# A change to a kernel

A Trainium2 kernel in raw Bass. Each change is traced through the code before it is run; then its result is given, and at the end why.

## The inputs

From the reference program:

~~~python
D_MODEL = 1024
BATCH = 1
SEQ = 256
DEPTH = 2
DEC_BATCH = 8
DEC_SEQ = 8
PAST_LEN = 1024
PAGE_SIZE = 128
F32 = jnp.float32
RMS_EPS = 1e-6
CONV_WIDTH = 4
SSD_HEADS = 8
SSD_HEAD_DIM = 64
SSD_INNER = SSD_HEADS * SSD_HEAD_DIM
SSD_GROUPS = 2
SSD_STATE = 64
SSD_CONV_DIM = SSD_INNER + 2 * SSD_GROUPS * SSD_STATE
SSD_CHUNK = 64
HG_HEADS = 4
HG_KEY = 128
HG_VAL = 128
HG_INNER = HG_HEADS * HG_VAL
HG_CHUNK = 16
MLA_HEADS = 8
MLA_Q_LORA = 256
MLA_KV_LORA = 256
MLA_NOPE = 64
MLA_ROPE = 32
MLA_V = 64
MLA_INNER = MLA_HEADS * MLA_V
ROPE_THETA = 10000.0
Q_BLOCK = 128
LRU_WIDTH = 512
LRU_BLOCKS = 8
LRU_BLOCK_DIM = LRU_WIDTH // LRU_BLOCKS
LRU_C = 8.0
N_BRANCH = 4
BRANCH_WIDTH = 512
IN_SIZES = (SSD_INNER, SSD_CONV_DIM, SSD_HEADS,
            HG_HEADS * HG_KEY, HG_HEADS * HG_KEY, HG_INNER, HG_INNER,
            MLA_Q_LORA, MLA_KV_LORA, MLA_ROPE,
            LRU_WIDTH, LRU_WIDTH,
            N_BRANCH * D_MODEL)
D_IN = sum(IN_SIZES)
MOE_GROUPS = 4
~~~

The reference program's inputs, by name, type and shape:

~~~text
x_prompt: float32 [1, 256, 1024]
x_sample: float32 [8, 8, 1024]
c_prompt: float32 [1, 1024]
c_sample: float32 [8, 1024]
cache_kv_latent: float32 [2, 80, 128, 256]
cache_k_rope: float32 [2, 80, 128, 32]
state_ssm: float32 [2, 8, 8, 64, 64]
state_ssm_conv: float32 [2, 8, 3, 768]
state_hgrn: float32 [2, 8, 4, 128, 128]
state_lru: float32 [2, 8, 512]
state_lru_conv: float32 [2, 8, 3, 512]
page_table: int32 [8, 8]
norm1_g: float32 [2, 1024]
norm2_g: float32 [2, 1024]
w_mod: float32 [2, 1024, 6144]
b_mod: float32 [2, 6144]
w_in: float32 [2, 1024, 9000]
ssd_conv_w: float32 [2, 4, 768]
ssd_conv_b: float32 [2, 768]
ssd_dt_bias: float32 [2, 8]
ssd_a_log: float32 [2, 8]
ssd_d: float32 [2, 8]
ssd_norm_g: float32 [2, 512]
hg_lb_raw: float32 [2, 512]
hg_norm_g: float32 [2, 128]
mla_q_norm_g: float32 [2, 256]
mla_w_uq: float32 [2, 256, 768]
mla_kv_norm_g: float32 [2, 256]
mla_w_ukv: float32 [2, 256, 1024]
lru_conv_w: float32 [2, 4, 512]
lru_conv_b: float32 [2, 512]
lru_w_r: float32 [2, 8, 64, 64]
lru_b_r: float32 [2, 512]
lru_w_i: float32 [2, 8, 64, 64]
lru_b_i: float32 [2, 512]
lru_a: float32 [2, 512]
w_branch: float32 [2, 4, 512, 1024]
w_out: float32 [2, 1024, 1024]
moe_w_grp: float32 [2, 1024, 4]
moe_b_grp: float32 [2, 4]
moe_w_rt: float32 [2, 1024, 32]
moe_b_rt: float32 [2, 32]
moe_w_gate: float32 [2, 32, 1024, 256]
moe_w_up: float32 [2, 32, 1024, 256]
moe_w_down: float32 [2, 32, 256, 1024]
final_norm_g: float32 [1024]
~~~

## The kernel

This version passes the check below. Parts that the changes do not touch are left out, as marked.

~~~python
from contextlib import ExitStack
import concourse.bass as bass
import numpy as np
from concourse import mybir
ALU = mybir.AluOpType
ACT = mybir.ActivationFunctionType
AX = mybir.AxisListType
F32 = mybir.dt.float32
I32 = mybir.dt.int32
U32 = mybir.dt.uint32
P = 128
DEPTH, D, SEQ, NB, TS = 2, 1024, 256, 8, 8
NSAMP = NB * TS
T = SEQ + NSAMP
KD = D // P
NREQ = 1 + NB
PAST, PAGE = 1024, 128
NPAGE = PAST // PAGE
KEY_ROW = 256 + 32
EPS = 1e-6
NH, HD, NST = 8, 64, 64
HG_LEVELS = (2, 4, 8, 16, 32, 64, 128, 256)
MH, NOPE, ROPE = 8, 64, 32
ATT_SCALE = float((NOPE + ROPE) ** -0.5)
# ... lines 25 to 30 stand in the diff
XBC0, LX0, HF0, Z0, HQ0, HI0, HG0, QD0, KVD0, LY0, GL0 = 0, 6, 10, 14, 18, 22, 26, 30, 32, 34, 38
NPROJ = 70
NDENSE = 40
SUM = 6
C_N1, C_N2, C_BMOD, C_CW, C_CB, C_SSDN, C_HG0, C_HG1, C_SEL, C_HGN, C_QN, C_KVN, C_BR, C_BI, C_LA, C_DSK, C_DTB, C_ALOG = (
    0, 8, 16, 64, 104, 114, 118, 122, 126, 127, 128, 130, 132, 136, 140, 144, 148, 149)
NCOLS = 150
class Chain:
    def __init__(self, sem):
        self.sem, self.n = sem, 0
    def link(self, eng, ins):
        self.n += 1
        ins.then_inc(self.sem, 1)
        eng.wait_ge(self.sem, self.n)
# ... lines 45 to 55 left out
    return K.nc.scalar.activation(out, total, ACT.Sqrt, bias=K.eps[:, 0:1], scale=1.0 / n)
def prompt(ap):
    return ap[:, :, 0:SEQ]
def sample(ap):
    return ap[:, :, SEQ:T].rearrange("p k (b t) -> p k b t", t=TS)
def mod_product(K, pe, bank, silu_c, panel, first, last):
    for q in range(4):
        mm = pe.matmul(K.ps[32 * q:32 * q + NREQ, bank, :], silu_c, panel[:, q * 512:(q + 1) * 512], start=first, stop=last)
# ... lines 64 to 66 left out
def mod_rows(K, dst, bank, part):
    for q in range(4):
        ins = K.nc.vector.tensor_copy(dst[32 * q:32 * q + NREQ, part, :], K.ps[32 * q:32 * q + NREQ, bank, :])
    return ins
def mod_rows_on_scalar(K, dst, bank):
    for q in range(4):
        ins = K.nc.scalar.copy(dst[32 * q:32 * q + NREQ, 0, :], K.ps[32 * q:32 * q + NREQ, bank, :])
# ... lines 74 to 76 left out
        mm = pe.transpose(K.ps[:, bank, m * P:(m + 1) * P], rows[:, part, m * P:(m + 1) * P], K.ident[:, :])
    return mm
def mod_add_bias(K, bank, i):
    return K.nc.vector.tensor_tensor(
        K.mod[:, 16 * i:16 * i + 16, :].rearrange("p (q m) r -> p q m r", q=4),
        K.ps[:, bank, :].rearrange("p (m q r) -> p q m r", m=4, q=4)[:, :, :, 0:NREQ],
        K.cols[:, C_BMOD + 16 * i:C_BMOD + 16 * i + 16].rearrange("p (q m) -> p q m", q=4).unsqueeze(3
                                                                 ).to_broadcast([P, 4, 4, NREQ]), ALU.add)
def norm_gain(K, n, c):
# ... lines 86 to 96 stand in the diff
    def __init__(self, K, l, win):
        self.K, self.l, self.win, self.done, self.copied, self.loaded = K, l, win, 0, 0, IN_SLOTS
    def load_tile(self, sp, i):
        n = self.FIRST + i
        sp.dma_start(self.win[:, n % IN_SLOTS], self.K.d["w_in"][self.l, n:n + 1].rearrange("o p k n -> p (o k) n")
# ... lines 102 to 108 stand in the diff
            sp.wait_ge(self.K.lsem("fl_done"), self.loaded - IN_SLOTS + 1)
            self.load_tile(sp, self.loaded)
            self.loaded += 1
    def products(self, pe, count):
        K = self.K
        for _ in range(min(count, self.TILES * KD - self.done)):
            i, k = self.done // KD, self.done % KD
            j = (self.FIRST + i) % IN_SLOTS
            if k == 0:
                pe.wait_ge(K.lsem(f"fl_loaded{j}"), 16 * (i // IN_SLOTS + 1))
                if i >= 2:
                    pe.wait_ge(K.lsem(f"fl_copied{i % 2}"), i // 2)
            mm = pe.matmul(K.ps[:, self.BANKS[i % 2], 0:T], self.win[:, j, k, :], K.h[:, k, :], start=(k == 0), stop=(k == KD - 1))
            if k == KD - 1:
                mm.then_inc(K.lsem("fl_done"), 1)
            self.done += 1
# ... lines 125 to 127 left out
    def copy(self, act, count=1):
        K = self.K
        for _ in range(count):
            i = self.copied
            act.wait_ge(K.lsem("fl_done"), i + 1)
            K.nc.scalar.copy(K.proj[:, self.FIRST + i, :], K.ps[:, self.BANKS[i % 2], 0:T]).then_inc(K.lsem(f"fl_copied{i % 2}"), 1)
            self.copied += 1
# ... lines 135 to 137 left out
def keep_warm(K, pe, bank, count):
    for _ in range(count):
        pe.matmul(K.ps[:, bank, 0:T], K.ones[:, :], K.causal[:, 0:T], start=True, stop=True)
def sum_over_partitions(K, pe, out, tiles, start=True):
    for n, tile in enumerate(tiles):
        mm = pe.matmul(out, K.ones[:, :], tile, start=(n == 0), stop=(n == len(tiles) - 1))
    return mm
def normalise_on_scalar(K, act, n, tag, scaled=False):
    s = K.sem
    for k in range(KD):
        if not scaled:
            act.wait_ge(s(tag + "_scaled"), k // 2 + 1)
        K.nc.scalar.activation(K.h[:, k, 0:SEQ], K.h[:, k, 0:SEQ], ACT.Identity, scale=K.gain[:, n, k, 0:1],
                               bias=K.mod[:, 24 * n + k, 0:1]).then_inc(s(tag + "_prompt"), 1)
def normalise_on_vector(K, dve, link, n, tag, rstd=None):
    v, s = K.nc.vector, K.sem
    def scale(i):
        v.tensor_tensor(K.h[:, 2 * i:2 * i + 2, :], K.x[:, 2 * i:2 * i + 2, :],
                        rstd.unsqueeze(1).to_broadcast([P, 2, T]), ALU.mult).then_inc(s(tag + "_scaled"), 1)
# ... lines 157 to 172 left out
def router_norm_stage(K, R, wb):
    nc, s = K.nc, K.sem
    with K.tile("n2_rstd_row", [P, T], F32) as rstd, nc.Block(no_gpsimd_drain=True) as block:
        @block.scalar
        def _(act):
            act.wait_ge(s("n2_added"), 1)
            root_of_mean(K, rstd[:, :], K.ps[:, 0, 0:T], D).then_inc(s("n2_root"), 1)
            normalise_on_scalar(K, act, 1, "n2")
        @block.vector
        def _(dve):
            v, link = nc.vector, lambda ins: K.vc.link(dve, ins)
            dve.wait_ge(s("n2_root"), 1)
            link(v.reciprocal(rstd[:, :], rstd[:, :]))
            normalise_on_vector(K, dve, link, 1, "n2", rstd[:, :])
# ... lines 187 to 206 left out
def final_norm_stage(K):
    nc, s = K.nc, K.sem
    rstd = end_rstd(K)
    with nc.Block(no_gpsimd_drain=True) as block:
        @block.vector
        def _(dve):
            v = nc.vector
            for k in range(KD):
                ins = v.scalar_tensor_tensor(out=K.h[:, k, :], in0=K.x[:, k, :], scalar=K.fin[:, k:k + 1], in1=rstd,
                                             op0=ALU.mult, op1=ALU.mult)
                if k % 4 == 3:
                    ins.then_inc(s("nf_ready"), 1)
        @block.sync
        def _(sp):
            for i in range(2):
# ... lines 222 to 235 stand in the diff
        @block.sync
        def _(sp):
# ... lines 238 to 257 stand in the diff
                             ).then_inc(K.lsem("h_stored"), 16)
        @block.tensor
        def _(pe):
            def late_mod(k):
                for n in range(2):
                    pe.wait_ge(s(f"late_loaded{n}"), k * 16 + 16)
# ... lines 264 to 376 stand in the diff
    act.wait_ge(s("dt_copied"), 1)
    link(a.activation(dtt[:, 0, :], K.dt[:, :], ACT.Identity, bias=K.cols[0:NH, C_DTB:C_DTB + 1]))
    link(a.activation(dtt[:, 1, :], dtt[:, 0, :], ACT.Abs))
# ... lines 380 to 386 stand in the diff
    link(v.tensor_scalar(dtt[:, 2, :], K.dt[:, :], K.acol[:, 0:1], -1.0, ALU.mult, ALU.mult))
    link(v.tensor_tensor_scan(K.acs[0:NH, :], K.keep[0:NH, :], dtt[:, 2, :], 0.0, ALU.mult, ALU.add))
    v.tensor_tensor(dtt[:, 0, 0:SEQ], K.acs[0:NH, SEQ - 1:SEQ].to_broadcast([NH, SEQ]), K.acs[0:NH, 0:SEQ], ALU.subtract)
# ... lines 390 to 436 stand in the diff
            flat[:, 2048:4096].rearrange("p (q b n) -> p q b n", q=4, b=NB))
def ssd_stage(K, l, F):
    nc, s = K.nc, K.sem
    REG = ((0, P, 0, SEQ, 0), (P, P, P, P, SEQ), (SEQ, NSAMP, SEQ, NSAMP, SEQ + P))
    SC = SEQ + P + NSAMP
    ACS_BANKS = (4, 5, 0)
    with ExitStack() as e:
        sb = lambda n, sh: e.enter_context(K.tile("t_" + n, sh, F32))
        xT, bT, rT = sb("ssd_xT", [P, 3, 512]), sb("ssd_bT", [P, 3, P]), sb("ssd_rT", [P, 3, 3, NH])
# ... lines 446 to 448 left out
        E, M = sb("ssd_E", [P, 2, SC]), sb("ssd_M", [P, 4, SC])
        h0T, h0 = ssd_states(K)
        hout = sb("ssd_hout", [P, 4, NREQ, NST])
# ... lines 452 to 457 left out
        block = e.enter_context(nc.Block(no_gpsimd_drain=True))
        XB, BB, CB = K.proj[:, XBC0:XBC0 + 4], K.proj[:, XBC0 + 4], K.proj[:, XBC0 + 5]
        @block.sync
        def _(sp):
            F.load(sp, 6)
            sp.wait_ge(s("ssd_state_used"), 2)
            sp.dma_start(K.d["o_ssm"][l], hout[:, :, :, :]).then_inc(s("ssm_stored"), 16)
            F.load(sp, 2)
            sp.wait_ge(s("ssm_stored"), 16)
        @block.tensor
        def _(pe):
            for r, (s0, n, _, _, _) in enumerate(REG):
# ... lines 470 to 472 left out
                for q, row in enumerate((K.acs[0:NH, :], K.dt, K.wend)):
                    c0 = 3 * P + (r * 3 + q) * NH
# ... lines 475 to 490 left out
            for n in range(2):
                for j in range(4):
                    for g in range(2):
                        half = slice(64 * g, 64 * g + 64)
# ... lines 495 to 528 left out
            for g in range(2):
# ... lines 530 to 532 left out
                for q in range(2):
                    for j in range(2):
                        own, c0 = slice(32 * j, 32 * j + 32), (2 * g + q) * P
# ... lines 536 to 543 left out
        def _(dve):
# ... lines 545 to 558 left out
            dve.sem_inc(s("ssd_tm_read"), 1)
# ... lines 560 to 575 left out
            dve.sem_inc(s("ssd_cbm"), 1)
# ... lines 577 to 632 left out
        def _(act):
            a = nc.scalar
            a.copy(K.acs[32:32 + NH, :], K.acs[0:NH, :]).then_inc(s("acs_twice"), 1)
            a.activation(zs, K.proj[:, Z0:Z0 + 4, :], ACT.Silu).then_inc(s("ssd_zs"), 1)
            act.wait_ge(s("ssd_acspair"), 1)
            a.activation(ep[:, :, :].rearrange("p q t -> p (q t)"), K.ps[:, 3, 0:4 * NSAMP], ACT.Exp).then_inc(s("ssd_ep"), 1)
            act.wait_ge(s("ssd_carried"), 1)
            for g in range(2):
                a.copy(carried[:, g].rearrange("p n c -> p (n c)"), K.ps[:, g, :]).then_inc(s("ssd_carried_copied"), 1)
            F.copy(act)
            for h in range(NH):
                act.wait_ge(s("ssd_seg"), h + 1)
                a.activation(E[:, h % 2, :], E[:, h % 2, :], ACT.Exp).then_inc(s("ssd_E"), 1)
# ... lines 646 to 655 left out
    for r, (s0, n, t0, m, c0) in enumerate(REG):
# ... lines 657 to 660 left out
def hgrn_scores_stage(K, l, G, F):
    nc, s = K.nc, K.sem
    TILES = ((0, P), (P, P), (SEQ, NSAMP))
    with (K.tile("u_hg_D", [P, 3, 4, T], F32) as Dk, K.tile("hg_mask", [P, len(HG_LEVELS) - 1, T], I32) as mask,
# ... lines 665 to 668 left out
        def _(sp):
            sp.dma_start(mask[:, :, :], K.d["k_mask"]).then_inc(s("hg_mask_loaded"), 16)
            F.load(sp, 5)
        def halves(ap, L):
            if L <= TS:
                w = ap.rearrange("p h (n c) -> p (h n) c", c=L)
            else:
                w = ap[:, :, 0:SEQ].rearrange("p h (n c) -> p h n c", c=L)
            if L <= TS:
                return w[:, :, 0:L // 2], w[:, :, L // 2:L], w[:, :, L // 2 - 1:L // 2].to_broadcast([P, 4 * T // L, L // 2])
            return (w[:, :, :, 0:L // 2], w[:, :, :, L // 2:L],
                    w[:, :, :, L // 2 - 1:L // 2].to_broadcast([P, 4, SEQ // L, L // 2]))
# ... lines 681 to 691 left out
        def _(dve):
            v, link = nc.vector, lambda ins: K.vc.link(dve, ins)
            link(v.memset(G.A[:, :, SEQ:T], 0.0))
            def decays(n):
                L = HG_LEVELS[n]
# ... lines 697 to 699 left out
                v.tensor_tensor(d2, b2, ref, ALU.subtract).then_inc(s("hg_seg"), 1)
            def weights(n):
                L = HG_LEVELS[n]
# ... lines 703 to 729 left out
            dve.sem_inc(s("hg_bank_free"), 1)
# ... lines 731 to 738 left out
        def _(act):
            for n, L in enumerate(HG_LEVELS):
                act.wait_ge(s("hg_seg"), n + 1)
                w = Dk[:, n % 3, :, 0:width(L)]
                nc.scalar.activation(w, w, ACT.Exp).then_inc(s("hg_D"), 1)
                if n >= 1:
                    F.copy(act, 2 if n == 1 else n % 2)
        @block.tensor
        def _(pe):
# ... lines 748 to 752 left out
            for n, L in enumerate(HG_LEVELS):
# ... lines 754 to 757 left out
                W = Dk[:, n % 3]
# ... lines 759 to 766 left out
def hgrn_output_stage(K, l, G, F):
    nc, s = K.nc, K.sem
    REG = ((0, P), (P, P), (SEQ, NSAMP))
    with ExitStack() as e:
# ... lines 771 to 777 left out
        block = e.enter_context(nc.Block(no_gpsimd_drain=True))
# ... lines 779 to 795 left out
        def _(dve):
# ... lines 797 to 812 left out
            v.tensor_tensor(kw[:, :, :], kw[:, :, :], G.k[:, :, :], ALU.mult).then_inc(s("hg_kw"), 1)
# ... lines 814 to 818 left out
            for h in range(4):
                if h >= 2:
                    dve.wait_ge(s("hg_state"), h - 1)
                v.tensor_tensor(vm[:, h % 2], vT[0:NSAMP, 2, h].unsqueeze(1).to_broadcast([NSAMP, NB // 2, P]),
                                K.ownb[:, :].unsqueeze(2).to_broadcast([NSAMP, NB // 2, P]), ALU.mult).then_inc(s("hg_vm"), 1)
# ... lines 824 to 838 left out
        def _(act):
# ... lines 840 to 843 left out
            a.activation(be[:, :, :], be[:, :, :], ACT.Exp).then_inc(s("hg_kw_exp"), 1)
            a.activation(K.proj[:, HG0:HG0 + 4, :], K.proj[:, HG0:HG0 + 4, :], ACT.Silu).then_inc(s("hg_silu"), 1)
# ... lines 846 to 862 left out
        def _(pe):
# ... lines 864 to 880 left out
            for h in range(4):
# ... lines 882 to 887 left out
                for b in range(NB):
                    r0, c0 = 32 * (b % 4), P * (b // 4)
# ... lines 890 to 918 left out
def lru_gates_on_scalar(K, act, link, U):
# ... lines 920 to 922 left out
    a.activation(U.soft[:, 1], U.soft[:, 0], ACT.Ln, bias=1.0).then_inc(s("lru_ln"), 1)
    for n in range(8):
        dst, c0, c = (U.r, C_BR, n) if n < 4 else (U.i, C_BI, n - 4)
# ... lines 926 to 928 left out
def lru_decay_on_scalar(K, act, U):
# ... lines 930 to 933 left out
    a.activation(U.r, U.r, ACT.Exp).then_inc(s("lru_a"), 1)
# ... lines 935 to 939 left out
def lru_log_decay(K, dve, link, U):
# ... lines 941 to 946 left out
    v.tensor_tensor(U.r, U.r, U.soft[:, 3].unsqueeze(2).to_broadcast([P, 4, T]), ALU.mult).then_inc(s("lru_loga"), 1)
# ... lines 948 to 982 left out
def mla_project_stage(K, l, A, F):
    nc, s = K.nc, K.sem
    with ExitStack() as e:
# ... lines 986 to 989 left out
        U = Core()
# ... lines 991 to 994 left out
        block = e.enter_context(nc.Block(no_gpsimd_drain=True))
# ... lines 996 to 1171 left out
def mla_prompt_stage(K, l, A, F):
    nc, s = K.nc, K.sem
    flat = K.proj[:, :, :].rearrange("p n t -> p (n t)")
    p_last = flat[:, 0:4 * SEQ].rearrange("p (h k) -> p h k", h=4)
    pT = flat[:, 4 * SEQ:4 * SEQ + 2 * MH * P].rearrange("p (j h q) -> p j h q", j=2, h=MH)
    with (K.tile("pr_stat", [P, 4, 4, 4], F32) as st, K.tile("pr_p", [P, 4, SEQ], F32) as p_first,
# ... lines 1178 to 1202 left out
        def _(sp):
            for g in range(2):
                load_keys(K, sp, l, g, A.pages[0], A.keys)
                load_values(K, sp, l, g, A.pages[0], A.values)
            F.load(sp, 4)
            A.pages[3] = page_numbers(K, sp, 3, slice(0, NPAGE // 2))
        @block.tensor
        def _(pe):
# ... lines 1211 to 1215 left out
            def turn(u):
                n, g, j = TURNS[u]
                pe.wait_ge(s("pr_p"), 2 * n + g + 1)
                if u >= 2:
                    pe.wait_ge(s("pr_pT_copied"), u - 1)
                for h in range(4):
                    mm = pe.transpose(K.ps[:, TURN_BANK[u], h * P:(h + 1) * P], p(n, g)[:, h, j * P:(j + 1) * P], K.ident[:, :])
                mm.then_inc(s("pr_pT"), 1)
# ... lines 1224 to 1281 left out
        def _(act):
            def exp(n, g):
                q = 2 * n + g
                act.wait_ge(s("pr_arg"), q + 1)
                for h in range(4):
                    ins = nc.scalar.activation(p(n, g)[:, h, :], scores(n, g)[:, h, :], ACT.Exp, scale=ATT_SCALE,
                                               bias=st[:, q, 1, h:h + 1], accum_out=st[:, q, 2, h:h + 1])
# ... lines 1289 to 1315 left out
def page_numbers(K, eng, n, columns=slice(0, NPAGE)):
    return [(r, j, eng.value_load(K.table[0:1, (2 * n + r) * NPAGE + j:(2 * n + r) * NPAGE + j + 1],
                                  min_val=0, max_val=K.n_pool - 1))
            for j in range(*columns.indices(NPAGE)) for r in range(2)]
# ... lines 1320 to 1327 left out
def mla_sample_stage(K, l, A, F):
    nc, s = K.nc, K.sem
    NK, PAIRS, HALF = PAST + NSAMP, NB // 2, NPAGE // 2
    PER_HALF = 16 * 2 * HALF
    SCORES, OWN, OUT, TURNED = (1, 0), 2, 3, (4, 5)
    with ExitStack() as e:
# ... lines 1334 to 1342 left out
        block = e.enter_context(nc.Block(no_gpsimd_drain=True))
# ... lines 1344 to 1362 left out
        def _(pe):
# ... lines 1364 to 1382 left out
            def turn(n, g):
                pe.wait_ge(s(f"sa_exp{g}"), n + 1)
                if g == 0:
                    pe.transpose(K.ps[0:NSAMP, OWN, P:2 * P], p[:, PAST:NK], K.ident[:, :])
                for j in range(HALF):
                    mm = pe.transpose(K.ps[:, TURNED[g], j * P:(j + 1) * P], p_half[g][:, j * P:(j + 1) * P], K.ident[:, :])
                mm.then_inc(s("sa_pT"), 1)
# ... lines 1390 to 1492 left out
        def _(sp):
            for n in range(1, MERGE_SLOTS):
                load_merge_panel(K, sp, l, n, wb)
# ... lines 1496 to 1510 left out
        def _(act):
            open_gates(K, 0)
        @block.vector
        def _(dve):
            dve.wait_ge(s("yc_done"), 1)
            nc.vector.tensor_copy(K.proj[:, HF0:HF0 + 4, SEQ:T], K.ps[:, 7, 0:4 * NSAMP].rearrange("p (q t) -> p q t", q=4))
# ... lines 1517 to 1596 left out
        def _(act):
            for n in range(1, 4):
                open_gates(K, n).then_inc(s("mg_gates"), 1)
            act.wait_ge(s("mg_read"), 32)
            nc.scalar.activation(squares[:, 5, 0:1], K.eps[:, 0:1], ACT.Sqrt)
            for m in range(KD):
                act.wait_ge(s("mg_x"), m + 1)
                if m >= 6:
                    act.wait_ge(s("n2_presum"), m - 5)
                nc.scalar.activation(squares[:, m if m < 6 else m - 5, :], K.x[:, m, :], ACT.Square).then_inc(s("n2_sq"), 1)
# ... lines 1607 to 1640 left out
def router_stage(K, l, R):
    nc, s = K.nc, K.sem
    with ExitStack() as e:
        sb = lambda n, sh: e.enter_context(K.tile("t_" + n, sh, F32))
        bias = R.b_router
# ... lines 1646 to 1649 left out
        block = e.enter_context(nc.Block(no_gpsimd_drain=True))
        REG = ((0, P), (P, P), (SEQ, NSAMP))
        @block.sync
        def _(sp):
            if not K.last:
                sp.wait_ge(s("mod_done"), 1)
                for j in range(2, SLOTS):
                    load_down(K, sp, l, slice(j, j + 1), j, R.w_down)
            sp.wait_ge(s("h_tm"), 3)
            load_expert(K, sp, l, slice(SLOTS - 1, SLOTS), SLOTS - 1)
# ... lines 1660 to 1697 left out
        def _(dve):
# ... lines 1699 to 1712 left out
            G, E = L[:, :, 0:4], L[:, :, 4:36].rearrange("p r (g e) -> p r g e", g=4)
# ... lines 1714 to 1779 left out
def experts_stage(K, l, R, turn):
    nc, s = K.nc, K.sem
    PAIRS, QUADS, AHEAD = NEXP // 2, NEXP // 4, SLOTS // 2
    X, LIST, GU, HT, DN = 0, 2, 4, 5, 6
    with ExitStack() as e_:
# ... lines 1785 to 1791 left out
        block = e_.enter_context(nc.Block(no_gpsimd_drain=True))
# ... lines 1793 to 1885 left out
        def _(pe):
            def turn_x(p, half):
# ... lines 1888 to 1890 left out
                for k in range(4):
                    c0 = (4 * half + k) * P
# ... lines 1893 to 1905 left out
            def pick_x(half):
                for k in range(4):
                    c0 = (4 * half + k) * P
# ... lines 1909 to 2141 left out
        def _(sp):
            sp.dma_start(K.silu_c[:, :, :], d["c"]).then_inc(once["c_loaded"], 16)
            sp.dma_start(K.x[:, :, :], d["x"]).then_inc(once["x_loaded"], 16)
            for k in range(KD):
                sp.dma_start(panels[:, k], d["w_mod"][0, 0, k]).then_inc(once[f"panel_loaded{k}"], 16)
            load_first_tiles(K, sp, 0, win)
            for name, dst in (("fin", K.fin), ("table", K.table), *((f"k_{n}", consts[n]) for n in consts if n not in first)):
                sp.dma_start(whole(dst), d[name]).then_inc(K.consts_loaded, 16)
            K.const_count = 16 * (2 + len(consts) - len(first))
        @block.gpsimd
        def _(pool):
            nc.gpsimd.memset(K.krope[:, :], 0.0).then_inc(once["krope_cleared"], 1)
            pool.wait_ge(once["krope_cleared"], 1)
# ... lines 2155 to 2207 left out
def build(nc, d, n_pool):
    K = Core()
    K.nc, K.d, K.n_pool = nc, d, n_pool
    with ExitStack() as ctx:
        def sb(name, shape, dt=F32):
            return ctx.enter_context(nc.sbuf_tensor("s_" + name, shape, dt))
# ... lines 2214 to 2218 left out
        def sem(name):
            if name not in phase_sems:
                phase_sems[name] = spare.pop() if spare else phase[0].enter_context(nc.semaphore(name))
            return phase_sems[name]
# ... lines 2223 to 2230 left out
                def _(sp):
                    for run in runs((*phase_sems.values(), *(layer_sems.values() if layer_too else ()))):
                        sp.sem_clear(run)
# ... lines 2234 to 2239 left out
        K.sem, K.lsem, K.retire = sem, layer_sems.get, retire
        K.tile = lambda name, shape, dt=F32, **where: nc.sbuf_tensor(f"{name}_{K.layer}", shape, dt, **where)
        K.ps = ctx.enter_context(nc.psum_tensor("ps", [P, 8, 512], F32))
        K.x, K.wide = sb("x", [P, KD, T]), sb("proj_and_h", [P, NPROJ + KD, T])
        K.proj, K.h = K.wide[:, 0:NPROJ, :], K.wide[:, NPROJ:NPROJ + KD, :]
        K.krope = sb("krope", [P, T])
        K.cols, K.mod, K.gain = sb("cols", [P, NCOLS]), sb("mod", [P, 48, NREQ]), sb("gain", [P, 2, 8, NREQ])
        K.silu_c, K.fin, K.table = sb("silu_c", [P, KD, NREQ]), sb("fin", [P, KD]), sb("table", [1, NB * NPAGE], I32)
# ... lines 2248 to 2252 left out
        K.ident, K.ones, K.causal, K.keep = (consts[n] for n in ("ident", "ones", "causal", "keep"))
        K.ownb, K.own = (consts[n] for n in ("ownb", "own"))
        K.cos, K.sin, K.sin_turned, K.turn, K.eye = (consts[n] for n in ("cos", "sin", "sin_turned", "turn", "eye"))
        K.row_select, K.eps, K.later, K.iota, K.slot, K.first_slot, K.token = (consts[n] for n in ("row_select", "eps", "later", "iota", "slot", "first_slot", "token"))
        K.consts_loaded = ctx.enter_context(nc.semaphore("consts_loaded"))
# ... lines 2258 to 2268 left out
                def _(sp):
                    for run in runs(once.values()):
                        sp.sem_clear(run)
        for l in range(DEPTH):
# ... lines 2273 to 2315 left out
            with ExitStack() as e:
                R = Core()
# ... lines 2318 to 2361 left out
    half = ROPE // 2
# ... lines 2363 to 2366 left out
    turn = np.zeros((ROPE, ROPE), f)
# ... lines 2368 to 2395 left out
def lay_out(w):
# ... lines 2397 to 2421 left out
    W = A["w_in"]
# ... lines 2423 to 2427 left out
    S = A["state_ssm"]
# ... lines 2429 to 2432 left out
    C, R = A["cache_kv_latent"], A["cache_k_rope"]
# ... lines 2434 to 2438 left out
    uq, half = A["mla_w_uq"].reshape(Lr, 2, P, MH, NOPE + ROPE), ROPE // 2
# ... lines 2440 to 2442 left out
    U = A["mla_w_ukv"].reshape(Lr, 256, MH, 128)
# ... lines 2444 to 2487 left out
~~~

## The check

Each version is built for the chip and then run in the instruction-level simulator with its race detector on. The run must end, and the outputs must be finite and agree with the reference within bounds. A version can fail by a data race, a semaphore race, a deadlock, NaN or inf, wrong values, a read of memory that it has not written, or a refusal by the build. The simulator fills memory that was never written with NaN and refuses most reads of bytes that still belong to an earlier tile.

## Change 1, to the kernel above

~~~diff
--- before.py
+++ after.py
@@ -25,6 +25,7 @@
 NEXP, HID = 32, 256
 CAP, SLOTS = 64, 6
 IN_SLOTS = 4
+PAIR_SLOTS, PAIRS_IN = 4, 20
 MAX_PASS = -(-T // CAP)
 BIG = 1e30
 BEYOND = 65536.0
@@ -86,11 +87,20 @@
     return K.nc.vector.scalar_tensor_tensor(out=K.gain[:, n], in0=K.mod[:, 24 * n + 8:24 * n + 16, :], scalar=1.0,
                                             in1=K.cols[:, c:c + 8].unsqueeze(2).to_broadcast([P, 8, NREQ]),
                                             op0=ALU.add, op1=ALU.mult)
-def load_in_panel(K, sp, l, n, j, win):
-    sp.dma_start(win[:, j], K.d["w_in"][l, n].rearrange("o p k n -> p (o k) n")).then_inc(K.sem(f"in_loaded{j}"), 16)
+def pair_slot(K, win, i):
+    j = i % PAIR_SLOTS
+    if j < 2:
+        return win[:, 2 * j:2 * j + 2]
+    flat = K.proj[:, :, :].rearrange("p n t -> p (n t)")[:, 55 * T + (j - 2) * 2 * D:55 * T + (j - 1) * 2 * D]
+    return flat.rearrange("p (o k c) -> p o k c", o=2, k=KD)
+def load_pair(K, sp, l, i, win):
+    for o in range(2):
+        n = 2 * i + o
+        sp.dma_start(pair_slot(K, win, i)[:, o], K.d["w_in"][l, n:n + 1].rearrange("o p k n -> p (o k) n")
+                     ).then_inc(K.sem(f"in_loaded{i % PAIR_SLOTS}"), 16)
 def load_first_tiles(K, sp, l, win):
-    for j in range(IN_SLOTS):
-        load_in_panel(K, sp, l, slice(j, j + 1), j, win)
+    for i in range(2):
+        load_pair(K, sp, l, i, win)
 class Filler:
     FIRST, TILES = NDENSE, NPROJ - NDENSE
     BANKS = (7, 6)
@@ -102,7 +112,8 @@
                        ).then_inc(self.K.lsem(f"fl_loaded{n % IN_SLOTS}"), 16)
     def load_first(self, sp):
         for i in range(IN_SLOTS):
-            sp.wait_ge(self.K.sem("in_tile_done"), self.FIRST - IN_SLOTS + i + 1)
+            sp.wait_ge(self.K.sem("in_m2"), PAIRS_IN - PAIR_SLOTS + i // 2)
+            sp.wait_ge(self.K.sem("in_s4"), PAIRS_IN - PAIR_SLOTS + i // 2)
             self.load_tile(sp, i)
     def load(self, sp, count):
         for _ in range(min(count, self.TILES - self.loaded)):
@@ -222,14 +233,24 @@
                 sp.wait_ge(s("nf_ready"), i + 1)
                 sp.dma_start(K.d["o_y"][:, 4 * i:4 * i + 4], K.h[:, 4 * i:4 * i + 4, :]).then_inc(s("y_stored"), 16)
             sp.wait_ge(s("y_stored"), 32)
+def turned_sums(K):
+    flat = K.proj[:, :, :].rearrange("p n t -> p (n t)")
+    t = flat[:, 40 * T:48 * T].rearrange("p (q k t) -> p q k t", q=4, k=KD // 2)
+    sums = flat[:, 48 * T:48 * T + 4 * KD // 2 * P].rearrange("p (b q k c) -> p b q k c", b=2, q=2, k=KD // 2)
+    return t, sums
 def projection_stage(K, l, G, win, wmod, F):
     nc, s = K.nc, K.sem
-    BANKS, NCONV = 5, 10
     MOD, SMALL = 5, 7
+    LOW, HIGH, HALF = slice(0, KD // 2), slice(KD // 2, KD), T // 2
     rows, wsm = spare_panel(wmod), wmod[:, 2, 0:KD * (ROPE + NH)].rearrange("p (k c) -> p k c", k=KD)
     dtt = wmod[0:NH, 2, 1024:1024 + 3 * T].rearrange("p (q t) -> p q t", q=3)
+    ht, sums = turned_sums(K)
+    left, right = slice(0, HALF), slice(HALF, T)
+    chain_bank, low_bank, high_bank = (0, 3), (1, 4), (SMALL, 2)
+    chain = lambda i, q: K.ps[:, chain_bank[i % 2], q * HALF:(q + 1) * HALF]
     with (K.tile("conv_in", [P, 10, NB, 3], F32) as cin, K.tile("conv_out", [P, 10, NREQ, 3], F32) as cout,
           K.tile("work", [P, 12 * T], F32) as work, K.tile("hg_lb", [P, 4, 4], F32) as lb,
+          K.tile("in_s4", [P, 2, KD // 2, P], F32) as last_sum, K.tile("in_u3", [P, HALF], F32) as u3,
           nc.Block(no_gpsimd_drain=True) as block):
         xx = work[:, 0:10 * CONV_X].rearrange("p (c x) -> p c x", c=10)
         t = work[:, :].rearrange("p (n h t) -> p n h t", n=3, h=4)
@@ -238,20 +259,28 @@
             if l:
                 load_first_tiles(K, sp, l, win)
             load_late_mod(K, sp, l, slice(0, 1), wmod)
+            for i in (2, 3):
+                load_pair(K, sp, l, i, win)
             for r in range(2):
                 sp.dma_start(K.selhead[32 * r:32 * r + NH, :, :], K.d["k_selhead"]).then_inc(s("sel_loaded"), 16)
             sp.dma_start(K.selpair[:, :, :], K.d["k_selpair"]).then_inc(s("sel_loaded"), 16)
-            for n in range(IN_SLOTS, NDENSE):
-                sp.wait_ge(s("in_tile_done"), n - IN_SLOTS + 1)
-                load_in_panel(K, sp, l, slice(n, n + 1), n % IN_SLOTS, win)
-                k = (n - 3) // IN_SLOTS
-                if n == IN_SLOTS * k + 3 and 1 <= k < KD:
+            for i in range(PAIR_SLOTS, PAIRS_IN):
+                if i == PAIR_SLOTS:
+                    sp.wait_ge(s("in_tile_done"), 2)
+                else:
+                    sp.wait_ge(s("in_m2"), i - PAIR_SLOTS)
+                    sp.wait_ge(s("in_s4"), i - PAIR_SLOTS)
+                load_pair(K, sp, l, i, win)
+                k = i // 2 - 1
+                if i % 2 == 0 and k < KD:
                     sp.wait_ge(s("late_used"), k)
                     load_late_mod(K, sp, l, slice(k, k + 1), wmod)
+            F.load_first(sp)
             h0T, h0 = ssd_states(K)
+            sp.wait_ge(s("in_m2"), PAIRS_IN - 1)
+            sp.wait_ge(s("in_s4"), PAIRS_IN - 1)
             sp.dma_start(h0T, K.d["ssm_T"][l]).then_inc(s("h0T_loaded"), 16)
             sp.dma_start(h0, K.d["ssm_P"][l]).then_inc(s("h0_loaded"), 16)
-            F.load_first(sp)
             if l == 0:
                 zeros = K.krope[P // 2:P, :].unsqueeze(1).to_broadcast([P // 2, 2 * D // 64, T])
                 sp.dma_start(K.d["rows"].rearrange("(p n) c -> p (n c)", p=P // 2).rearrange("p (a t) -> p a t", t=T), zeros
@@ -264,113 +293,233 @@
                 for n in range(2):
                     mm = mod_product(K, pe, MOD + n, K.silu_c[:, k, :], wmod[:, n], k == 0, k == KD - 1)
                 mm.then_inc(s("late_used"), 1)
+            def product(out, weights, values):
+                for k in range(KD // 2):
+                    mm = pe.matmul(out, weights[:, k, :], values[:, k, :], start=(k == 0), stop=(k == KD // 2 - 1))
+                return mm
+            def seven_products(i):
+                pair, old = pair_slot(K, win, i), i - 2
+                low, high = low_bank[i % 2], high_bank[i % 2]
+                pe.wait_ge(s(f"in_loaded{i % PAIR_SLOTS}"), (i // PAIR_SLOTS) * 32 + 32)
+                if i == 2:
+                    pe.wait_ge(s("in_copied"), 1)
+                if old > 0:
+                    pe.wait_ge(s("in_u3"), old)
+                product(chain(i, 0), pair[:, 0, LOW], K.h[:, LOW, left])
+                if i == 1:
+                    pe.wait_ge(s("in_turned"), 4)
+                pe.wait_ge(s("in_s2"), i)
+                product(chain(i, 1), sums[:, i % 2, 1], ht[:, 1])
+                pe.wait_ge(s("in_s3"), i)
+                product(chain(i, 2), pair[:, 1, LOW], ht[:, 2]).then_inc(s("in_m7"), 1)
+                if i == 2:
+                    pe.wait_ge(s("dt_copied"), 1)
+                if old > 0:
+                    pe.wait_ge(s("in_c12"), old)
+                product(K.ps[:, high, right], sums[:, i % 2, 0], ht[:, 0]).then_inc(s("in_m5"), 1)
+                product(K.ps[:, high, left], pair[:, 1, HIGH], ht[:, 3]).then_inc(s("in_m4"), 1)
+                if i == 1:
+                    pe.wait_ge(s("in_copied"), 2)
+                if old > 0:
+                    pe.wait_ge(s("in_c11"), old)
+                product(K.ps[:, low, left], pair[:, 0, HIGH], K.h[:, HIGH, left]).then_inc(s("in_m2"), 1)
+                pe.wait_ge(s("in_s4"), i)
+                product(K.ps[:, low, right], last_sum[:, i % 2], K.h[:, HIGH, right]).then_inc(s("in_m3"), 1)
             if l:
-                keep_warm(K, pe, BANKS - 1, 3)
+                keep_warm(K, pe, high_bank[1], 3)
             else:
-                pe.matmul(K.ps[:, BANKS - 1, 0:T], K.ones[:, :], K.x[:, 0, :], start=True, stop=True)
-            for n in range(NDENSE):
-                j, freed = n % IN_SLOTS, n - BANKS + 1
-                pe.wait_ge(s(f"in_loaded{j}"), (n // IN_SLOTS) * 16 + 16)
-                if 1 <= freed <= NCONV:
-                    pe.wait_ge(s("in_copied"), freed)
-                if freed > NCONV:
-                    pe.wait_ge(s("in_evacuated"), freed - NCONV)
+                pe.matmul(K.ps[:, high_bank[1], 0:T], K.ones[:, :], K.x[:, 0, :], start=True, stop=True)
+            pe.wait_ge(s("in_loaded0"), 32)
+            for n in range(2):
                 for k in range(KD):
                     if n == 0:
                         pe.wait_ge(s("n1_prompt"), k + 1)
                         pe.wait_ge(s("n1_samples"), k // 2 + 1)
-                    mm = pe.matmul(K.ps[:, n % BANKS, 0:T], win[:, j, k, :], K.h[:, k, :], start=(k == 0), stop=(k == KD - 1))
+                    mm = pe.matmul(K.ps[:, 4 * n, 0:T], win[:, n, k, :], K.h[:, k, :], start=(k == 0), stop=(k == KD - 1))
                 mm.then_inc(s("in_tile_done"), 1)
-                if n == NCONV - 1:
-                    pe.wait_ge(s("small_loaded"), 16)
-                    for k in range(KD):
-                        mm = pe.matmul(K.ps[0:ROPE + NH, SMALL, 0:T], wsm[:, k, :], K.h[:, k, :],
-                                       start=(k == 0), stop=(k == KD - 1))
-                    mm.then_inc(s("small_done"), 1)
-                if n % 4 == 3 and n < 4 * KD:
-                    late_mod(n // 4)
-                if n == NDENSE - 2:
+            pe.wait_ge(s("small_loaded"), 16)
+            for k in range(KD):
+                mm = pe.matmul(K.ps[0:ROPE + NH, SMALL, 0:T], wsm[:, k, :], K.h[:, k, :],
+                               start=(k == 0), stop=(k == KD - 1))
+            mm.then_inc(s("small_done"), 1)
+            for i in range(1, PAIRS_IN):
+                seven_products(i)
+                if i % 2 == 1 and i < 2 * KD:
+                    late_mod(i // 2)
+                if i == PAIRS_IN - 2:
                     pe.wait_ge(s("late_rows_copied"), 1)
                     mod_turn(K, pe, rows, 0, MOD)
                     mod_turn(K, pe, rows, 1, MOD + 1).then_inc(s("late_turned"), 1)
+        @block.gpsimd
+        def _(pool):
+            for i in range(1, PAIRS_IN):
+                pair = pair_slot(K, win, i)
+                a11, a21, a22 = pair[:, 0, LOW], pair[:, 1, LOW], pair[:, 1, HIGH]
+                pool.wait_ge(s(f"in_loaded{i % PAIR_SLOTS}"), (i // PAIR_SLOTS) * 32 + 32)
+                if i > 2:
+                    pool.wait_ge(s("in_m5"), i - 2)
+                nc.gpsimd.tensor_tensor(sums[:, i % 2, 0], a21, a22, ALU.add).then_inc(s("in_s1"), 1)
+                pool.wait_ge(s("in_s1"), i)
+                nc.gpsimd.tensor_tensor(a21, a11, a21, ALU.subtract).then_inc(s("in_s3"), 1)
         @block.vector
         def _(dve):
             v, link = nc.vector, lambda ins: K.vc.link(dve, ins)
+            done, work_done = [0], [0]
+            def second_sum(i):
+                dve.wait_ge(s(f"in_loaded{i % PAIR_SLOTS}"), (i // PAIR_SLOTS) * 32 + 32)
+                dve.wait_ge(s("in_s1"), i)
+                if i > 2:
+                    dve.wait_ge(s("in_m5"), i - 2)
+                    dve.wait_ge(s("in_s4"), i - 2)
+                v.tensor_tensor(sums[:, i % 2, 1], sums[:, i % 2, 0], pair_slot(K, win, i)[:, 0, LOW], ALU.subtract
+                                ).then_inc(s("in_s2"), 1)
+            def last_weight_sum(i):
+                dve.wait_ge(s("in_s2"), i)
+                if i > 2:
+                    dve.wait_ge(s("in_m3"), i - 2)
+                v.tensor_tensor(last_sum[:, i % 2], pair_slot(K, win, i)[:, 0, HIGH], sums[:, i % 2, 1], ALU.subtract
+                                ).then_inc(s("in_s4"), 1)
+            def add_products(i):
+                n, low, high = 2 * i, low_bank[i % 2], high_bank[i % 2]
+                halves = lambda ap: ap.rearrange("p (q t) -> p q t", q=2)
+                dve.wait_ge(s("in_m1_copied"), i)
+                dve.wait_ge(s("in_m7"), i)
+                v.tensor_tensor(K.proj[:, n, right], chain(i, 1), K.proj[:, n, left], ALU.add).then_inc(s("in_u2"), 1)
+                dve.wait_ge(s("in_u2"), i)
+                v.tensor_tensor(u3[:, :], chain(i, 2), K.proj[:, n, right], ALU.add).then_inc(s("in_u3"), 1)
+                dve.wait_ge(s("in_u3"), i)
+                dve.wait_ge(s("in_m4"), i)
+                v.tensor_tensor(halves(K.proj[:, n + 1, :]), halves(K.ps[:, high, 0:T]),
+                                u3[:, :].unsqueeze(1).to_broadcast([P, 2, HALF]), ALU.add).then_inc(s("in_c22"), 1)
+                dve.wait_ge(s("in_m3"), i)
+                v.tensor_tensor(K.proj[:, n, :], K.ps[:, low, 0:T], K.proj[:, n, :], ALU.add).then_inc(s("in_c11"), 1)
+                dve.wait_ge(s("in_c11"), i)
+                v.tensor_tensor(K.proj[:, n, right], K.ps[:, high, right], K.proj[:, n, right], ALU.add
+                                ).then_inc(s("in_c12"), 1)
+            def next_pair():
+                i = done[0] = done[0] + 1
+                if i > 1:
+                    add_products(i - 1)
+                if i + 2 < PAIRS_IN:
+                    second_sum(i + 2)
+                if i + 1 < PAIRS_IN:
+                    last_weight_sum(i + 1)
+            def pairs_until(i):
+                while done[0] < i:
+                    next_pair()
+            def step(elements):
+                work_done[0] += elements
+                if work_done[0] >= STEP and done[0] < PAIRS_IN:
+                    work_done[0] = 0
+                    next_pair()
+            def pair_ready(i):
+                pairs_until(i + 1)
+                if i:
+                    for name in ("in_c12", "in_c22"):
+                        dve.wait_ge(s(name), i)
             normalise_on_vector(K, dve, link, 0, "n1", end_rstd(K) if l else None)
-            for n in range(NCONV):
+            second_sum(1)
+            dve.wait_ge(s("n1_prompt"), KD)
+            dve.wait_ge(s("n1_samples"), KD // 2)
+            link(v.tensor_tensor(ht[:, 0], K.h[:, LOW, right], K.h[:, LOW, left], ALU.subtract))
+            dve.sem_inc(s("in_turned"), 1)
+            v.tensor_tensor(ht[:, 1], K.h[:, HIGH, right], ht[:, 0], ALU.subtract).then_inc(s("in_turned"), 1)
+            v.tensor_tensor(ht[:, 2], K.h[:, HIGH, right], K.h[:, LOW, right], ALU.subtract).then_inc(s("in_turned"), 1)
+            dve.wait_ge(s("in_turned"), 3)
+            v.tensor_tensor(ht[:, 3], K.h[:, HIGH, left], ht[:, 1], ALU.subtract).then_inc(s("in_turned"), 1)
+            for n in range(2):
                 dve.wait_ge(s("in_tile_done"), n + 1)
-                v.tensor_copy(K.proj[:, n, :], K.ps[:, n % BANKS, 0:T]).then_inc(s("in_copied"), 1)
+                v.tensor_copy(K.proj[:, n, :], K.ps[:, 4 * n, 0:T]).then_inc(s("in_copied"), 1)
+            last_weight_sum(1)
             dve.wait_ge(K.consts_loaded, K.const_count)
             dve.wait_ge(s("small_done"), 1)
             v.tensor_copy(K.krope[0:ROPE, :], K.ps[0:ROPE, SMALL, 0:T])
             v.tensor_copy(K.dt[:, :], K.ps[ROPE:ROPE + NH, SMALL, 0:T]).then_inc(s("dt_copied"), 1)
+            second_sum(2)
             link(v.memset(rows[:, :, :], 0.0))
-            dve.wait_ge(s("in_copied"), NCONV)
-            conv_on_vector(K, dve, link, xx, cin, cout)
-            dt_on_vector(K, dve, link, dtt)
-            dve.wait_ge(s("in_evacuated"), HF0 + 4 - NCONV)
-            hgrn_gates_on_vector(K, dve, link, G, t, lb)
+            dve.wait_ge(s("in_copied"), 2)
+            conv_on_vector(K, dve, link, xx, cin, cout, pair_ready, step)
+            pairs_until(CONV_END + 1)
+            dt_on_vector(K, dve, link, dtt, step)
+            pair_ready(HF0 // 2 + 1)
+            hgrn_gates_on_vector(K, dve, link, G, t, lb, step, pairs_until)
+            pairs_until(2 * KD + 1)
             dve.wait_ge(s("late_used"), KD)
             mod_rows(K, rows, MOD, 0)
             mod_rows(K, rows, MOD + 1, 1).then_inc(s("late_rows_copied"), 1)
+            pairs_until(PAIRS_IN - 1)
             dve.wait_ge(s("late_turned"), 1)
             mod_add_bias(K, MOD, 1)
             link(mod_add_bias(K, MOD + 1, 2))
             norm_gain(K, 1, C_N2)
+            pairs_until(PAIRS_IN)
         @block.scalar
         def _(act):
             a, link = nc.scalar, lambda ins: K.ac.link(act, ins)
+            taken = [0]
+            def copies_until(i):
+                while taken[0] < min(i, PAIRS_IN - 1):
+                    taken[0] += 1
+                    act.wait_ge(s("in_m7"), taken[0])
+                    a.copy(K.proj[:, 2 * taken[0], left], chain(taken[0], 0)).then_inc(s("in_m1_copied"), 1)
+            def turn(count=1):
+                copies_until(taken[0] + count)
             normalise_on_scalar(K, act, 0, "n1", scaled=(l == 0))
             act.dma_start(wsm[:, :, :], K.d["w_small"][l]).then_inc(s("small_loaded"), 16)
             act.dma_start(cin[:, :, :, :], K.d["conv_state"][l]).then_inc(s("conv_in_loaded"), 16)
-            def evacuate(n0, n1):
-                for n in range(n0, n1):
-                    act.wait_ge(s("in_tile_done"), n + 1)
-                    a.copy(K.proj[:, n, :], K.ps[:, n % BANKS, 0:T]).then_inc(s("in_evacuated"), 1)
-                    if 24 <= n < 24 + NPAGE:
-                        for pair in (1, 2):
-                            K.value_pages[pair] += page_numbers(K, act, pair, slice(n - 24, n - 23))
             K.value_pages = {1: [], 2: []}
             act.wait_ge(K.consts_loaded, K.const_count)
             dt_on_scalar(K, act, link, dtt)
-            evacuate(NCONV, 18)
+            turn()
+            for pair in (1, 2):
+                for n in range(NPAGE):
+                    K.value_pages[pair] += page_numbers(K, act, pair, slice(n, n + 1))
+                    if n % 2:
+                        turn()
+            copies_until(CONV_END)
             act.wait_ge(s("conv_done"), 1)
-            XBC = K.proj[:, XBC0:XBC0 + 6, :]
-            a.activation(XBC, XBC, ACT.Silu)
+            for c in range(0, 6, 2):
+                XBC = K.proj[:, XBC0 + c:XBC0 + c + 2, :]
+                a.activation(XBC, XBC, ACT.Silu)
+            copies_until(CONV_END + 1)
             act.dma_start(K.d["o_conv"][l], cout[:, :, :, :]).then_inc(s("conv_stored"), 16)
             act.wait_ge(s("wend_arg"), 1)
             a.activation(dtt[:, 1, :], dtt[:, 0, :], ACT.Exp).then_inc(s("wend_exp"), 1)
-            evacuate(18, 24)
-            hgrn_gates_on_scalar(K, act, link, G, t, lb)
-            evacuate(24, NDENSE)
+            hgrn_gates_on_scalar(K, act, link, G, t, lb, copies_until)
+            copies_until(PAIRS_IN)
             act.wait_ge(s("conv_stored"), 16)
 TAPS = 4
 SEG = TS + TAPS - 1
 CONV_S0 = TAPS - 1 + SEQ
 CONV_X = CONV_S0 + NB * SEG
-def conv_on_vector(K, dve, link, xx, cin, cout):
+STEP, CONV_END, NUMER_END = 3400, 9, 14
+def conv_on_vector(K, dve, link, xx, cin, cout, pair_ready, step):
     v, s, W = K.nc.vector, K.sem, TAPS - 1
     seg = xx[:, :, CONV_S0:CONV_X].rearrange("p c (b t) -> p c b t", t=SEG)
     v.memset(xx[:, :, 0:W], 0.0)
-    v.tensor_copy(xx[:, :, W:CONV_S0], prompt(K.proj)[:, XBC0:XBC0 + 10, :])
-    for b in range(NB):
-        v.tensor_copy(xx[:, :, CONV_S0 + b * SEG + W:CONV_S0 + (b + 1) * SEG],
-                      K.proj[:, XBC0:XBC0 + 10, SEQ + b * TS:SEQ + (b + 1) * TS])
     dve.wait_ge(s("conv_in_loaded"), 16)
-    link(v.tensor_copy(seg[:, :, :, 0:W], cin[:, :, :, :]))
-    v.tensor_copy(cout[:, :, 0, :], xx[:, :, SEQ:CONV_S0])
-    v.tensor_copy(cout[:, :, 1:NREQ, :], seg[:, :, :, TS:SEG])
-    for w in range(TAPS):
-        for c in range(10):
-            tile = XBC0 + c
-            tap = K.cols[:, C_CW + 4 * c + w:C_CW + 4 * c + w + 1]
-            for y, x in ((K.proj[:, tile, 0:SEQ], xx[:, c, w:w + SEQ]),
-                         (K.proj[:, tile, SEQ:T].rearrange("p (b t) -> p b t", t=TS), seg[:, c, :, w:w + TS])):
-                if w == 0:
-                    ins = v.tensor_scalar(y, x, tap, K.cols[:, C_CB + c:C_CB + c + 1], ALU.mult, ALU.add)
-                else:
-                    ins = v.scalar_tensor_tensor(out=y, in0=x, scalar=tap, in1=y, op0=ALU.mult, op1=ALU.add)
-        link(ins)
+    v.tensor_copy(seg[:, :, :, 0:W], cin[:, :, :, :])
+    for p in range(5):
+        pair_ready(p)
+        c0 = 2 * p
+        both = slice(c0, c0 + 2)
+        v.tensor_copy(xx[:, both, W:CONV_S0], prompt(K.proj)[:, XBC0 + c0:XBC0 + c0 + 2, :])
+        link(v.tensor_copy(seg[:, both, :, W:SEG], sample(K.proj[:, XBC0 + c0:XBC0 + c0 + 2, :])))
+        v.tensor_copy(cout[:, both, 0, :], xx[:, both, SEQ:CONV_S0])
+        v.tensor_copy(cout[:, both, 1:NREQ, :], seg[:, both, :, TS:SEG])
+        step(900)
+        for w in range(TAPS):
+            for c in (c0, c0 + 1):
+                tile = XBC0 + c
+                tap = K.cols[:, C_CW + 4 * c + w:C_CW + 4 * c + w + 1]
+                for y, x in ((K.proj[:, tile, 0:SEQ], xx[:, c, w:w + SEQ]),
+                             (K.proj[:, tile, SEQ:T].rearrange("p (b t) -> p b t", t=TS), seg[:, c, :, w:w + TS])):
+                    if w == 0:
+                        ins = v.tensor_scalar(y, x, tap, K.cols[:, C_CB + c:C_CB + c + 1], ALU.mult, ALU.add)
+                    else:
+                        ins = v.scalar_tensor_tensor(out=y, in0=x, scalar=tap, in1=y, op0=ALU.mult, op1=ALU.add)
+                link(ins)
+                step(620)
     dve.sem_inc(s("conv_done"), 1)
 def dt_on_scalar(K, act, link, dtt):
     a, s = K.nc.scalar, K.sem
@@ -380,7 +529,7 @@
     link(a.activation(K.acol[:, :], K.cols[0:NH, C_ALOG:C_ALOG + 1], ACT.Exp))
     link(a.activation(dtt[:, 1, :], dtt[:, 1, :], ACT.Exp, scale=-1.0))
     a.activation(dtt[:, 2, :], dtt[:, 1, :], ACT.Ln, bias=1.0).then_inc(s("dt_ready"), 1)
-def dt_on_vector(K, dve, link, dtt):
+def dt_on_vector(K, dve, link, dtt, step):
     v, s = K.nc.vector, K.sem
     dve.wait_ge(s("dt_ready"), 1)
     link(v.scalar_tensor_tensor(out=K.dt[:, :], in0=dtt[:, 0, :], scalar=0.0, in1=dtt[:, 2, :], op0=ALU.max, op1=ALU.add))
@@ -390,47 +539,71 @@
     ac = K.acs[0:NH, SEQ:T].rearrange("p (b t) -> p b t", t=TS)
     v.tensor_tensor(dtt[:, 0, SEQ:T].rearrange("p (b t) -> p b t", t=TS),
                     ac[:, :, TS - 1:TS].to_broadcast([NH, NB, TS]), ac, ALU.subtract).then_inc(s("wend_arg"), 1)
+    step(STEP)
     dve.wait_ge(s("wend_exp"), 1)
     v.tensor_tensor(K.wend[:, :], dtt[:, 1, :], K.dt[:, :], ALU.mult)
-def hgrn_gates_on_scalar(K, act, link, G, t, lb):
+def hgrn_gates_on_scalar(K, act, link, G, t, lb, copies_until):
     a, s, x = K.nc.scalar, K.sem, K.proj[:, HF0:HF0 + 4, :]
     act.wait_ge(s("lb_diff"), 1)
     a.activation(lb[:, 3, :], lb[:, 3, :], ACT.Sigmoid).then_inc(s("lb_sig"), 1)
-    a.activation(G.k[:, :, :], x, ACT.Sigmoid, scale=-1.0).then_inc(s("hg_sig"), 1)
-    link(a.activation(t[:, 0], x, ACT.Abs))
-    a.activation(t[:, 0], t[:, 0], ACT.Exp, scale=-1.0).then_inc(s("hg_eabs"), 1)
+    halves = (slice(0, 2), slice(2, 4))
+    copies_until(CONV_END + 2)
+    for half in halves:
+        a.activation(G.k[:, half, :], x[:, half, :], ACT.Sigmoid, scale=-1.0).then_inc(s("hg_sig"), 1)
+    copies_until(CONV_END + 3)
+    for half in halves:
+        ins = a.activation(t[:, 0, half], x[:, half, :], ACT.Abs)
+    link(ins)
+    for half in halves:
+        a.activation(t[:, 0, half], t[:, 0, half], ACT.Exp, scale=-1.0).then_inc(s("hg_eabs"), 1)
     act.wait_ge(s("hg_arg"), 1)
-    a.activation(t[:, 1], t[:, 1], ACT.Exp)
-    a.activation(t[:, 2], t[:, 2], ACT.Exp).then_inc(s("hg_e"), 1)
+    for n in (1, 2):
+        for half in halves:
+            a.activation(t[:, n, half], t[:, n, half], ACT.Exp).then_inc(s("hg_e"), 1)
+    copies_until(NUMER_END)
     act.wait_ge(s("hg_numer"), 1)
-    a.activation(t[:, 1], t[:, 1], ACT.Ln).then_inc(s("hg_ln"), 1)
-    act.wait_ge(s("hg_eabs"), 1)
-    a.activation(t[:, 0], t[:, 0], ACT.Ln, bias=1.0).then_inc(s("hg_ln"), 1)
-def hgrn_gates_on_vector(K, dve, link, G, t, lb):
+    for half in halves:
+        a.activation(t[:, 1, half], t[:, 1, half], ACT.Ln).then_inc(s("hg_ln"), 1)
+    act.wait_ge(s("hg_eabs"), 2)
+    for half in halves:
+        a.activation(t[:, 0, half], t[:, 0, half], ACT.Ln, bias=1.0).then_inc(s("hg_ln"), 1)
+def hgrn_gates_on_vector(K, dve, link, G, t, lb, step, pairs_until):
     v, s, x = K.nc.vector, K.sem, K.proj[:, HF0:HF0 + 4, :]
     bc = lambda c: c.unsqueeze(2).to_broadcast([P, 4, T])
     v.tensor_tensor(lb[:, 3, :], K.cols[:, C_HG1:C_HG1 + 4], K.cols[:, C_HG0:C_HG0 + 4], ALU.subtract
                     ).then_inc(s("lb_diff"), 1)
     v.tensor_scalar(t[:, 1], x, 0.0, None, ALU.min)
     v.tensor_scalar(t[:, 2], x, 0.0, -1.0, ALU.max, ALU.mult).then_inc(s("hg_arg"), 1)
+    step(2100)
     dve.wait_ge(s("lb_sig"), 1)
     link(v.tensor_scalar(lb[:, 0, :], lb[:, 3, :], K.cols[:, C_SEL:C_SEL + 1], None, ALU.mult))
     v.tensor_scalar(lb[:, 1, :], lb[:, 0, :], -1.0, 1.0, ALU.mult, ALU.add)
     link(v.tensor_scalar(lb[:, 2, :], lb[:, 0, :], 0.0, None, ALU.is_equal))
-    dve.wait_ge(s("hg_sig"), 1)
+    pairs_until(CONV_END + 2)
+    dve.wait_ge(s("hg_sig"), 2)
     v.tensor_tensor(G.k[:, :, :], G.k[:, :, :], bc(lb[:, 1, :]), ALU.mult)
-    dve.wait_ge(s("hg_e"), 1)
+    step(1500)
+    pairs_until(CONV_END + 3)
+    dve.wait_ge(s("hg_e"), 4)
     link(v.tensor_tensor(t[:, 2], t[:, 2], bc(lb[:, 0, :]), ALU.mult))
+    step(1500)
     link(v.tensor_tensor(t[:, 1], t[:, 1], t[:, 2], ALU.add))
+    step(1500)
     v.tensor_scalar(t[:, 1], t[:, 1], LN_FLOOR, None, ALU.max).then_inc(s("hg_numer"), 1)
     dve.wait_ge(s("hg_numer"), 1)
     link(v.tensor_scalar(t[:, 2], x, -LOG_LN_FLOOR, 0.0, ALU.add, ALU.min))
+    step(800)
     link(v.tensor_tensor(t[:, 2], t[:, 2], bc(lb[:, 2, :]), ALU.mult))
-    dve.wait_ge(s("hg_ln"), 2)
+    step(1500)
+    pairs_until(NUMER_END)
+    dve.wait_ge(s("hg_ln"), 4)
     link(v.tensor_tensor(t[:, 1], t[:, 1], t[:, 0], ALU.subtract))
+    step(1500)
     link(v.tensor_tensor(t[:, 1], t[:, 1], t[:, 2], ALU.add))
+    step(1500)
     for h in range(4):
         v.tensor_tensor_scan(G.b[:, h, :], K.keep[:, :], t[:, 1, h, :], 0.0, ALU.mult, ALU.add)
+        step(800)
 def ssd_states(K):
     flat = K.proj[:, :, :].rearrange("p n t -> p (n t)")[:, (NPROJ - 16) * T:(NPROJ - 3) * T]
     return (flat[:, 0:2048].rearrange("p (b c) -> p b c", b=NB),
~~~

### Trace

1. Hunks in order.
 - Constants: `PAIR_SLOTS, PAIRS_IN = 4, 20`.
 - `load_in_panel` becomes `pair_slot`/`load_pair`. Slots 0 and 1 are `win[:, 0:2]` and `win[:, 2:4]`; slots 2 and 3 lie in `K.proj` from 55*T.
 - `Filler.load_first` waits on `in_m2` and `in_s4`.
 - `turned_sums` places `ht` at 40T..48T and `sums` from 48T.
 - `projection_stage` gets new tiles `in_s4` and `in_u3`, PSUM banks 0/3, 1/4 and 7/2, a GpSimd block, and about sixteen new semaphores.
 - `conv_on_vector` works pair by pair, with `step` calls.
 - `dt_on_vector` and the hgrn gates gain `step`, `copies_until`, `pairs_until`, and work in halves.

2. Algebra. Let A be a weight pair and B be `K.h`, cut at k=4 and t=160. S1=A21+A22, S2=S1-A11, S3=A11-A21, S4=A12-S2. `ht` holds T1=B12-B11, T2=B22-T1, T3=B22-B12, and B21-T2. The chain holds P1, P6=S2*T2, P7=S3*T3. `in_u2` gives P1+P6; `u3` adds P7. The lower tile is u3 plus [A22(B21-T2), S1*T1], which is C21 and C22. The upper is [P2, P3]+[P1, U2], then S1*T1 on the right: C11 and C12. These are correct Winograd signs. Rounding grows modestly in fp32.

3. Regions. `K.proj` has 70*320=22400 columns. `ht` is 12800..15360 (16*160). `sums` is 15360..17408. Slots 2 and 3 are 17600..21696. None overlap, and results use 0..12800. `ssd_states` covers 17280..21440, which overlaps the end of `sums` and slots 2 and 3. Can the h0 DMAs land early? They wait `in_m2` and `in_s4` at 19. Pair 19's P2 follows P1, P6, P7, P5 and P4 on the PE, and the Trainium skill's TensorE page states that matmuls complete in program order. P7 waited `in_s3` 19, and DVE's S2/S4 reads are covered by `in_s2` and `in_s4`. P3 reads only `last_sum` and `K.h`. Closed.

4. Slot reuse. Load 4 waits `in_tile_done` 2, as pair 0 is plain. Load 5 waits `in_m2` 1 and `in_s4` 1, so pair 1 is finished; load 19 waits 15. The loaded count is 32 per pair: pair 4 waits 64, pair 19 waits 4*32+32=160. Two DMAs share the semaphore but every wait is for the full sum, and the next load of that slot follows consumption. The filler's tile 40 uses win slot 0, the place of pair 16, and waits 16; tile 42 waits 17. Matches.

5. PSUM. Pair 0 uses banks 0 and 4. Pair 1 uses chain 3, high 2, low 4, and its low writes wait `in_copied` 2. Pair 2 uses chain 0 (after `in_copied` 1), high 7 (after `dt_copied`), low 1. Pair 3 onward waits `in_u3`, `in_c12`, `in_c11` at i-2. Does `in_u3` free the chain from ACT too? DVE waited `in_m1_copied` i before it. Does `in_c12` cover the `in_c22` read? DVE issued that earlier, and ScalarE/VectorE queues are strict FIFO per the Trainium skill; `in_c12` is the later increment. Readers wait `in_m7`, `in_m4`, `in_m3`, each set when its bank is finished. ACT and DVE never share the chain bank at once. Three groups of 160 make 480 columns; each group finishes before the next start clears bits, and the PSUM page says only bits are cleared, not data. MOD banks 5 and 6 stay apart.

6. GpSimd. It touches SBUF only. S1 reads A21, then `pool.wait_ge(s("in_s1"), i)` precedes overwriting A21 with S3. The write to `sums[i%2, 0]` waits `in_m5` i-2, which itself followed `in_s2` i-2, so DVE's read is done as well. DVE's `sums[.,1]` write waits `in_m5` and `in_s4` i-2; `last_sum` waits `in_m3` i-2. Read-after-write pairs `in_s2`, `in_u2`, `in_u3`, `in_c11` are each waited. The `u3` rewrite follows the prior `in_c11` wait and later DVE work. Each `add_products` instruction has one PSUM input. Closed.

7. `ht`. DVE waits `n1_prompt` 8 and `n1_samples` 4. T1 is linked; then one `sem_inc` and two increments give 3, waited before the fourth write; PE waits 4. Good.

8. Deadlock at the start. DVE: `second_sum(1)`, `ht`, two copies, `last_weight_sum(1)`, dt copy, `second_sum(2)`. PE: pair 0, small, pair 1 needing s2, s3, turned 4, s4 1, then late_mod(0). Pair 2 needs `dt_copied`. SP issues pairs 2 and 3 without waits on them. `next_pair` 1 issues s2(3), needing `in_m5` 1, and s4(2). At middle trip i, add(i-1) needs s4(i-1), given at trip i-2; s2(i+2) needs P5 of pair i, which needs u3(i-2) and c12(i-2), given at trip i-1. No cycle. SP's late load k at load 2k+2 waits late_mod(k-1), at pair 2k-1, already loaded.

9. Can `step` run DVE to trip 20 before `late_rows_copied`? That would hang, since pair 19 comes after PE's wait. Count with threshold 3400 and reset to 0. Each conv p adds 900 and 8*620. p=0 leaves done 2 with 1860; p=1 done 4 with 0; p=2 done 5 with 1860; p=3 done 7; p=4 done 8 with 1860. `pairs_until(10)`; dt's 3400 gives 11. Hgrn: 2100+1500 gives 12; 1500+1500+800 gives 13; `pairs_until(14)`, with 1500+1500+1500 giving 15; scans reach 3200. Then 17, `late_used` 8 (late_mod(7) at pair 15), rows, and 19 needs only pair 18. Trip 20 comes after `late_turned`. No hang.

10. ACT against DVE. One turn plus eight page turns take 9 copies; m7(9) needs u3(7), trip 8, which conv reaches with copies up to 7. `conv_done` is therefore reached. Trip 11 needs copy 10, issued before ACT's `wend_arg` wait. `lb_sig` is set before copy 11. Copy 12 needs u3(10), trip 11. Copy 14 needs u3(12), trip 13, which DVE reaches after `hg_numer` with copy 12 already made. `hg_ln` 4 follows. The new totals agree: `hg_sig` 2, `hg_e` 4, `hg_ln` 4, `hg_eabs` 2.

11. Conv data. Pair p is read after `in_c12` and `in_c22` reach p; xx and seg copies are linked before taps overwrite proj. `[P,2,8,8]` views agree on both sides. The 3-column prefixes are written by memset and cin before p=0's link. hgrn's tiles 10..13 are pairs 5 and 6; `pair_ready(6)` waits 6 on both, and ACT reads follow `lb_diff`. Work's reuse as `t` follows conv. Page values stay in order within each list.

12. Unseen: `end_rstd`'s location, on which layer 1's early writes to proj 48T.. bear; the semaphore total; and the SBUF total, where growth is 4096+640 bytes. None can be formed from printed lines.

13. No printed line yields a fault. The riskiest access is the h0 DMA over slots 2 and 3 and the end of `sums`, closed by `sp.wait_ge(s("in_m2"), PAIRS_IN - 1)` with `in_s4`. A pass is forecast, with residual doubt on the unseen lines of step 12.

Verdict before the run: it passes the check (chance of passing: 75 in 100).

### Result

The version passed the check.

## Why change 1 passed

A near version failed with a data race:

~~~text
PsumBankConflict: PSUM bank conflict (core 0): PE WRITE(ps) and the earlier DVE READ(ps) both use PSUM bank 7, partitions 0-31, and nothing orders them: the earlier instruction is DVE instruction #28 and engine PE is only synchronized with DVE instructions through #24.
Prior Instruction I-1245 : DVE TensorCopy wait:S[small_done]>=1 out=[dt.float32@s_krope_set:[[320, 32], [1, 320]]] in=[dt.float32@ps_set+3584:[[4096, 32], [1, 320]]] 
[cut]
~~~

From that version to this one (the hunks that bear on the fault; 10 others are left out):

~~~diff
--- before.py
+++ after.py
@@ -247,5 +247,5 @@
     ht, sums = turned_sums(K)
     left, right = slice(0, HALF), slice(HALF, T)
-    chain_bank, low_bank, high_bank = (0, 3), (1, 4), (2, SMALL)
+    chain_bank, low_bank, high_bank = (0, 3), (1, 4), (SMALL, 2)
     chain = lambda i, q: K.ps[:, chain_bank[i % 2], q * HALF:(q + 1) * HALF]
     with (K.tile("conv_in", [P, 10, NB, 3], F32) as cin, K.tile("conv_out", [P, 10, NREQ, 3], F32) as cout,
~~~

The easiest place to break is bank 7. `SMALL` is 7, and the vector engine drains the small product from it into `K.krope` and `K.dt`; `dt_copied` is raised on the second copy. The first pair to write bank 7 must wait for that.

Here `high_bank = (SMALL, 2)`, indexed by `i % 2`, so pair 1 writes bank 2 and pair 2 is the first in bank 7. `if i == 2: pe.wait_ge(s("dt_copied"), 1)` stands before its S1 product.

The near version had `(2, SMALL)`. The wait is not in the hunk shown, and the ten left out are given as not bearing on the fault, so it is taken to have stood there too; but pair 1 wrote bank 7 one pair before it. The message fits: a PE write to bank 7 against the DVE TensorCopy that waits `small_done` and writes `s_krope_set`, with PE synchronised only through DVE instruction #24 while that copy is #28. The PE instruction is not printed; pair 1's first high-bank product is the likely one.

The deciding rule is in the message and agrees with the PSUM page: two engines in one bank and quadrant need an ordering. The other differing hunks have no run that isolates them.

On a chip. No chip run of this version is shown, and a pass in the simulator leaves that open.

The trace in hindsight. The forecast was right. Step 5 decided it: "high 7 (after `dt_copied`)" is the line the near version's failure turns on, with bank 2 for pair 1. Recounted and holding: regions up to 21696, the loaded count 160, the trip counts to 15 in step 9, nine copies in step 10, and 4096+640 bytes in step 12. Step 13 ranked the h0 DMA as riskiest; that closing is sound, but the near run broke at bank 7. Step 12 rested on left-out lines; the result settles its doubts on semaphores, space and layer 1's early writes, for the simulator and build only.

To carry over. When PSUM banks are assigned by loop parity and a wait is pinned to one iteration, check that this iteration is the first to write the bank whose earlier reader the wait covers.
